# Two transformer layers: attention, layer norms and a routed mixture of experts

A Trainium2 kernel in raw Bass, and a series of changes to it. Each change is traced through the code, then its result is given.

The kernel runs two layers, each with attention, a layer norm, a sixteen-expert mixture and a second layer norm; every engine has its own program, and semaphores alone order them. The sync engine streams weights in the order of `STREAM` into the eight slots of `ring`, and for expert chunks also into a ninth place, `extra`, laid over attention buffers that are idle by then. Each of these loads first waits in `slot_free` until the bytes are free, and their readers wait for the count that `landing` computes. The experts run in eight pairs: the tensor engine gathers the rows that are copied into `XeT`, forms gate, up and down products, and `combine` adds each pair's `Yp` into PSUM banks 4 to 7. The scalar, vector and Pool engines split weights, evacuate PSUM, route tokens and build the one-hot tables, and spare rounds handle experts with more than 64 tokens.

## The inputs

The reference program's inputs, by name, type and shape:

~~~text
x: float32 [1, 256, 1024]
nsa_w_in: float32 [1, 1024, 2608]
nsa_w_out: float32 [1, 1024, 1024]
nsa_cmp_k_w1: float32 [1, 2048, 256]
nsa_cmp_k_w2: float32 [1, 256, 64]
nsa_cmp_v_w1: float32 [1, 2048, 256]
nsa_cmp_v_w2: float32 [1, 256, 64]
nsa_cmp_k_pos: float32 [1, 32, 64]
nsa_cmp_v_pos: float32 [1, 32, 64]
moba_w_in: float32 [1, 1024, 3072]
moba_w_out: float32 [1, 1024, 1024]
router_w: float32 [1024, 16]
router_bias: float32 [16]
moe_w_gate: float32 [2, 16, 1024, 512]
moe_w_up: float32 [2, 16, 1024, 512]
moe_w_down: float32 [2, 16, 512, 1024]
ln_g: float32 [2, 2, 1024]
ln_b: float32 [2, 2, 1024]
~~~

## The kernel

This version passes the check below. Parts that the changes do not touch are left out, as marked.

~~~python
from collections import namedtuple
from contextlib import ExitStack
import numpy as np
import concourse.bass as bass
from concourse import mybir
F32 = mybir.dt.float32
F32R = mybir.dt.float32r
BF16 = mybir.dt.bfloat16
I32 = mybir.dt.int32
ALU = mybir.AluOpType
ACT = mybir.ActivationFunctionType
AX = mybir.AxisListType
P = 128
D, S = 1024, 256
T = S // P
KJ = D // P
H, DH = 16, 64
G, HPG = 4, 4
UNIT = 512
NEG = -1e30
ALPHA = 4.0 ** 0.25
EPS = 1e-5
CL, CS = 32, 16
NC = (S - CL) // CS + 1
CH = 256
E, EG = 16, 4
FE = 512
FJ = FE // P
PAIRS = E // 2
SLOTS = 64
ROUNDS = S // SLOTS
WBUF = 3
SLOT = 8
DUOS = PAIRS // 2
CONST = {}
# ... lines 36 to 41 left out
NCONST = _at
def constants():
    c = np.zeros((P, NCONST), np.float32)
    def put(name, a):
        at, n = CONST[name]
        c[:a.shape[0], at:at + n] = a.reshape(a.shape[0], n)
# ... lines 48 to 55 left out
    def rope(pos):
        ang = pos.astype(f)[:, None] * inv[None, :]
        cos, sin = np.cos(ang), np.sin(ang)
        return np.concatenate([cos, cos], 1), np.concatenate([-sin, sin], 1)
    cos, sin = rope(np.arange(S))
    tiles = lambda a: a.reshape(T, P, -1).transpose(1, 0, 2)
    put("cosk", tiles(cos))
    put("sink", tiles(sin))
# ... lines 64 to 67 left out
    put("ccos", np.tile(cos, (G, 1)))
    put("csin", np.tile(sin, (G, 1)))
    m = np.full((S, CS), NEG, f)
    m[:, 0:NC] = np.where(end[None, :] <= np.arange(S)[:, None], 0.0, NEG)
    put("cmask", tiles(m))
    put("side", (p[:, None] // CS % 2 == np.arange(2)[None, :]) * 1.0)
    put("valid", tiles((np.arange(S) >= CL - 1)[:, None] * 1.0))
    put("slot", np.broadcast_to(np.arange(SLOTS) + 1, (P, SLOTS)))
    put("lower", np.broadcast_to(np.where(np.arange(EG)[None, :] < np.arange(EG)[:, None], -1.2e-38, 0.0), (P, EG, EG)))
    return c
def build(nc, x, consts, w_in0, w_out0, cmp_kw1, cmp_kw2, cmp_vw1, cmp_vw2, cmp_kpos, cmp_vpos,
          w_in1, w_out1, router_w, router_b, w_gate, w_up, w_down, ln_g, ln_b, out):
    ctx = ExitStack()
    with ctx:
        def sb(name, shape, dt=F32):
            return ctx.enter_context(nc.sbuf_tensor(name, shape, dt))
        def sem(name):
            return ctx.enter_context(nc.semaphore(name))
        ring = sb("ring", [P, SLOT, KJ * UNIT])
        wh = sb("wh", [P, WBUF, UNIT], F32R)
        wl = sb("wl", [P, WBUF, UNIT], F32R)
        cst = sb("cst", [P, NCONST])
        X = sb("X", [P, T, D])
        xh = sb("xh", [P, KJ, S], F32R)
        xl = sb("xl", [P, KJ, S], F32R)
        R2 = sb("R2", [P, T * D])
        R3 = sb("R3", [P, T * D])
        R4 = sb("R4", [P, T * D])
        R56 = sb("R56", [P, 6 * D])
        R5, R6 = R56[:, 0:3 * D], R56[:, 3 * D:6 * D]
        extra = R56[:, 2 * D:6 * D]
        small = sb("small", [P, 832])
        rw = sb("rw", [P, KJ, E])
        identb = sb("identb", [P, P], BF16)
        causalb = sb("causalb", [P, 3 * P], BF16)
        cmaskb = sb("cmaskb", [P, T, CS], BF16)
        over = sb("over", [1, 2], I32)
        ps = ctx.enter_context(nc.psum_tensor("ps", [P, 8, 512], F32))
        def const(name):
            at, n = CONST[name]
            return cst[:, at:at + n]
        ident = const("ident")
        used = [0]
        def tiny(n):
            used[0] += n
            assert used[0] <= 832
            return small[:, used[0] - n:used[0]]
        qT = R2[:, :].rearrange("p (j t) -> p j t", j=KJ)
        OT = [R6[:, 1536 + j * S:1536 + (j + 1) * S] for j in range(6)] + [R5[:, 2304 + j * S:2304 + (j + 1) * S] for j in range(2)]
        xTr = R3[:, :].rearrange("p (j t) -> p j t", j=KJ)
        Xp = [v[:, :, :].rearrange("p j t -> p (j t)").rearrange("p (a j c) -> p a j c", a=T, j=KJ) for v in (xh, xl)]
        XeT = [v[:, :].rearrange("p (j c) -> p j c", j=KJ) for v in (R2, R3)]
        stage = [R6[:, n * UNIT:(n + 1) * UNIT] for n in range(2)]
        rope_b = [R6[:, (2 + n) * UNIT:(3 + n) * UNIT] for n in range(2)]
        Pb = [R5[:, n * 768:(n + 1) * 768] for n in range(3)]
        PTb = [R6[:, n * 768:(n + 1) * 768].rearrange("p (a k) -> p a k", a=2) for n in range(2)]
        wgt = R5[:, 2048:2432].rearrange("p (j c) -> p j c", j=KJ)
        lnw = R5[:, 0:2 * D].rearrange("p (w c) -> p w c", w=2)
        stat_kv = [R5[:, n * 1024:(n + 1) * 1024].rearrange("p (m g n) -> p m g n", m=CL // 2, g=G) for n in range(2)]
        raw = R2[:, :].rearrange("p (a g u c) -> p a g u c", a=T, g=2 * G, u=2)
        hg = R4[:, D:D + CH]
        hgT = R4[:, D + 256:D + 384].rearrange("p (k c) -> p k c", k=2)
        w2 = R4[:, D + 512:D + 768].rearrange("p (w k c) -> p w k c", w=2, k=2)
        kcT = R4[:, D + 768:D + 832]
        Pc = R4[:, D:D + 512]
        vblk = R4[:, D + 512:D + 768].rearrange("p (u c) -> p u c", u=2)
        vcols = R3[:, D + 256:D + 768].rearrange("p (k u c) -> p k u c", k=2, u=2)
        PTc = R3[:, D + 256:D + 768].rearrange("p (u t) -> p u t", u=2)
        kca = R3[:, D:D + 64]
        kcb = R3[:, D + 64:D + 128]
        kcr = R3[:, D + 128:D + 256]
        hid = R4[:, 0:FE]
        sg = R4[:, FE:2 * FE]
        hT = R4[:, 2 * FE:3 * FE].rearrange("p (k c) -> p k c", k=FJ)
        Pm = wh[:, 0].rearrange("p (a e c) -> p a e c", a=T, e=4)
        GP = R4[:, 3 * FE:4 * FE].rearrange("p (a e c) -> p a e c", a=T, e=4)
        PmT = wl[:, 2].rearrange("p (b a c) -> p b a c", b=2, a=T)
        Yp = [[wh[:, 1 + w] for w in range(2)], [wl[:, w] for w in range(2)]]
        gates = tiny(T * 3 * H).rearrange("p (a h) -> p a h", a=T)
        posT = tiny(2 * 16).rearrange("p (w m) -> p w m", w=2)
        sums = tiny(12).rearrange("p (b t a) -> p b t a", b=3, t=T)
        nmax = tiny(8).rearrange("p (b a h) -> p b a h", b=2, a=T)
        coef = tiny(12).rearrange("p (b t a) -> p b t a", b=3, t=T)
        bst = tiny(T * 12).rearrange("p (a h s) -> p a h s", a=T, h=2)
        mv = tiny(T * 2).rearrange("p (a s) -> p a s", a=T)
# ... lines 153 to 163 left out
        gsel = tiny(T * EG)
        sel = tiny(T * E).rearrange("p (a e) -> p a e", a=T)
        wsum = tiny(T)
        pos = tiny(T * E).rearrange("p (a e) -> p a e", a=T)
        gate = tiny(T * E).rearrange("p (a e) -> p a e", a=T)
        slot_gate = tiny(1)
        cmax = tiny(T * H)
        csum = tiny(T * H)
        x_in, ident_in, c_in, s_in = sem("x_in"), sem("ident_in"), sem("c_in"), sem("s_in")
        landed = [[sem(f"landed{s}_{h}") for h in range(2)] for s in range(SLOT + 1)]
        w_hi, w_lo, w_used = sem("w_hi"), sem("w_lo"), sem("w_used")
        cmpw_used = sem("cmpw_used")
        bconst = sem("bconst")
        out_done = sem("out_done")
        padded, round_over = sem("padded"), sem("round_over")
        dve_step, pool_step = sem("dve_step"), sem("pool_step")
        LS = namedtuple("LS", "xt xh xt_sb proj rope_mul roped copied tr tr_copied s_done mx exp coef scaled "
                              "pt pt_sb pv ot_sb mix ln_in")
        L = LS(*(sem(n) for n in LS._fields))
        base = [LS(*[0] * len(LS._fields)),
                LS(xt=4, xh=4, xt_sb=4, proj=11, rope_mul=8, roped=8, copied=7, tr=8, tr_copied=8, s_done=16, mx=16, exp=16,
                   coef=16, scaled=16, pt=16, pt_sb=32, pv=16, ot_sb=8, mix=4, ln_in=32)]
        kcvc_t, stat_done, gelu, hg_t, hgt_sb, w2_done, kc_rope, kc_add, kct, kct_sb, v_blocks = (
            sem(n) for n in "kcvc_t stat_done gelu hg_t hgt_sb w2_done kc_rope kc_add kct kct_sb v_blocks".split())
        c_scored, c_less, c_exp, c_scaled, c_t, c_t_sb = (sem(f"cmp_{n}") for n in "scored less exp scaled t t_sb".split())
        LN = namedtuple("LN", "stats rstd x_ready")
        N = LN(*(sem(f"ln_{n}") for n in LN._fields))
        def ready(k, t, w):
            return 2 * (k * T + t) + w + 1
        RT = namedtuple("RT", "xt xt_sb logits score sel pos hot table over xp xl ln_in")
        R = RT(*(sem(f"route_{n}") for n in RT._fields))
        rbase = [RT(*[0] * len(RT._fields)), RT(xt=4, xt_sb=4, logits=T, score=T, sel=T, pos=T, hot=1, table=1, over=1,
                                               xp=2 * T, xl=2 * T, ln_in=32)]
        RD = namedtuple("RD", "gate_done up_done gathered onehot gp silu h xe xa gt gsum ht ht_sb y0 y y_hi y_lo comb")
        main = RD(*(sem(f"{n}_main") for n in RD._fields))
        XD = namedtuple("XD", "w " + " ".join(RD._fields) + " shift")
        spare = [XD(*(sem(f"{n}_more{l}") for n in XD._fields)) for l in range(2)]
        NSA_COLS = [1024, 1536, 2048, 0, 512]
        ROPE0 = [2, 0]
        ROPED = [8, 8]
        LAST = [11, 12]
        U0 = [0, 7]
        OUT = [5, 6, 13, 14]
        STREAM = ([("unit", 0), ("unit", 1), ("unit", 2), ("cmp", 0), ("cmp", 1), ("unit", 3), ("unit", 4), ("unit", 5),
                   ("unit", 6)] + [("moe", n) for n in range(6 * PAIRS)] + [("unit", u) for u in range(7, 15)]
                  + [("moe", 6 * PAIRS + n) for n in range(6 * PAIRS)])
        AT = {what: c for c, what in enumerate(STREAM)}
        LASTDOWN = 6 * PAIRS - 2
        def places_of_stream():
            slots, before, line = [], [], [(None, n) for n in range(SLOT)]
            for what in STREAM:
                if what[0] == "moe" and what[1] % (6 * PAIRS) == SLOT:
                    held, n = None, SLOT
                else:
                    if what[0] != "moe":
                        line = [x for x in line if x[1] != SLOT]
                    held, n = line.pop(0)
                slots.append(n)
                before.append(held)
                line.append((what, n))
            return slots, before
        SLOT_OF, BEFORE = places_of_stream()
        in_halves = lambda what: what[0] != "moe" or what[1] % (6 * PAIRS) >= LASTDOWN
        def in_slot(what):
            n = SLOT_OF[AT[what]]
            return ring[:, n] if n < SLOT else extra
        def landing(what, h):
            c = AT[what]
            n = sum(1 for b in range(c + 1) if SLOT_OF[b] == SLOT_OF[c] and (h == 0 or in_halves(STREAM[b])))
            return landed[SLOT_OF[c]][h], 16 * n
        def wait_consumed(eng, what):
            kind, n = what
            if kind == "cmp":
                eng.wait_ge(cmpw_used, 1)
            elif kind == "moe":
                i, k = divmod(n, 6)
                eng.wait_ge((main.gate_done, main.up_done, main.y)[k // 2], i + 1)
            elif n in OUT:
                l, w = divmod(OUT.index(n), 2)
                eng.wait_ge(L.mix, base[l].mix + T + w + 1)
            else:
                eng.wait_ge(w_lo, chunk(n, KJ - 1) + 1)
        GATES = 5 * KJ
        chunk = lambda u, j: u * KJ + j if u < 5 else GATES + 1 + (u - 7) * KJ + j
        def wait_buffer(eng, c):
            c -= WBUF
            if c < 0:
                return
            if c == GATES:
                eng.wait_ge(L.proj, 11)
                return
            l, v, j = (0, c // KJ, c % KJ) if c < GATES else (1, (c - GATES - 1) // KJ, (c - GATES - 1) % KJ)
            if j == KJ - 1:
                eng.wait_ge(L.proj, base[l].proj + 2 * (v + 1))
            else:
                eng.wait_ge(w_used, (5 * l + v) * (KJ - 1) + j + 1)
        def ropes(l, n):
            return max(0, min(n + 1 - ROPE0[l], ROPED[l]))
        def copies(l, n):
            return min(n + 1, 6) + (n >= 10) if l == 0 else max(0, n + 1 - 8)
        ITEMS = [[(jq, br, 2 * (br - 1) + jq // 4, [256 * (br - 1) + 64 * (2 * (jq // 4) + a) for a in range(2)])
                  for jq in range(H // 2) for br in (1, 2)],
                 [(j, 1, j, [128 * j + 64 * a for a in range(2)]) for j in range(H // 2)]]
        BRANCHES = [2, 1]
        block = ctx.enter_context(nc.Block())
        @block.sync
        def _(sp):
            def unit_src(u):
                if u < 5:
                    return w_in0[:, NSA_COLS[u]:NSA_COLS[u] + UNIT]
                if u < 7:
                    return w_out0[:, (u - 5) * UNIT:(u - 4) * UNIT]
                if u < 13:
                    return w_in1[:, (u - 7) * UNIT:(u - 6) * UNIT]
                return w_out1[:, (u - 13) * UNIT:(u - 12) * UNIT]
            def slot_free(what):
                if BEFORE[AT[what]]:
                    wait_consumed(sp, BEFORE[AT[what]])
                elif SLOT_OF[AT[what]] == SLOT:
                    l = what[1] // (6 * PAIRS)
                    sp.wait_ge(L.mix, base[l].mix + 2 * T)
            def load_unit(u):
                what = ("unit", u)
                slot_free(what)
                for h in range(2):
                    sp.dma_start(in_slot(what).rearrange("p (j n) -> p j n", j=KJ)[:, 4 * h:4 * h + 4],
                                 unit_src(u).rearrange("(j p) n -> p j n", p=P)[:, 4 * h:4 * h + 4]
                                 ).then_inc(landing(what, h)[0], 16)
            def load_cmp(s, w):
                what = ("cmp", s)
                slot_free(what)
                for h in range(2):
                    m = slice(8 * h, 8 * h + 8)
                    sp.dma_start(in_slot(what).rearrange("p (m n) -> p m n", m=CL // 2)[:, m],
                                 w.rearrange("(m p) n -> p m n", p=P)[:, m]).then_inc(landing(what, h)[0], 16)
            def expert_src(l, e, k):
                one = bass.ds(e, 1) if not isinstance(e, int) else slice(e, e + 1)
                if k < 2:
                    return (w_gate, w_up)[k][l, one].rearrange("a (p j) n -> p (a j n)", p=P)
                return w_down[l, one].rearrange("a (p k) n -> p (a k n)", p=P)
            def load_expert(n):
                what = ("moe", n)
                slot_free(what)
                i, k = divmod(n, 6)
                l, i = divmod(i, PAIRS)
                if in_halves(what):
                    if k == 5:
                        for h in range(2):
                            for e in range(2):
                                to = ("moe", n - 1 + e)
                                c = slice(2 * D * h, 2 * D * (h + 1))
                                sp.dma_start(in_slot(to)[:, c], expert_src(l, 2 * i + e, 2)[:, c]).then_inc(landing(to, h)[0], 16)
                    return
                sp.dma_start(in_slot(what), expert_src(l, 2 * i + k % 2, k // 2)).then_inc(landing(what, 0)[0], 16)
            def load_ln(k, signal):
                l, s = k // 2, k % 2
                sp.dma_start(lnw[:, 0], ln_g[l, s:s + 1].to_broadcast([P, D])).then_inc(signal, 16)
                sp.dma_start(lnw[:, 1], ln_b[l, s:s + 1].to_broadcast([P, D])).then_inc(signal, 16)
            def spare_rounds(rd, l):
                with sp.Fori(0, ROUNDS - 1) as rho:
                    with sp.Fori(0, PAIRS) as i:
                        experts = [sp.snap(2 * i), sp.snap(2 * i + 1)]
                        sp.wait_ge(rd.gathered, sp.snap(2 * i + 2 * PAIRS * rho + 1))
                        for k in range(3):
                            for e in range(2):
                                sp.dma_start(ring[:, 2 * k + e], expert_src(l, experts[e], k)).then_inc(rd.w, 16)
                    sp.wait_ge(rd.comb, 2 * T * PAIRS * (rho + 1))
                    sp.sem_inc(round_over, 1)
# ... lines 332 to 334 left out
            sp.dma_start(cst[:, P:], consts[:, P:]).then_inc(c_in, 16)
            for s, (w2_, pos_) in enumerate(((cmp_kw2, cmp_kpos), (cmp_vw2, cmp_vpos))):
                sp.dma_start(w2[:, s], w2_.rearrange("(k p) n -> p k n", p=P)).then_inc(s_in, 16)
                sp.dma_start(posT[:, s], pos_).then_inc(s_in, 16)
# ... lines 339 to 347 left out
            for l in range(2):
                B, C = base[l], rbase[l]
                ahead = SLOT - 2
                if l:
                    for u in range(7, 15):
                        load_unit(u)
                for n in range(ahead):
                    load_expert(6 * PAIRS * l + n)
                sp.wait_ge(L.pt, B.pt + len(ITEMS[l]))
                load_ln(2 * l, L.ln_in)
                for n in range(ahead, SLOT + 1):
                    load_expert(6 * PAIRS * l + n)
                sp.wait_ge(N.x_ready, ready(2 * l, T - 1, 1))
                load_ln(2 * l + 1, R.ln_in)
                for n in range(SLOT + 1, 6 * PAIRS):
                    load_expert(6 * PAIRS * l + n)
                sp.wait_ge(R.over, C.over + 1)
                most = sp.value_load(over[0:1, 0:1], min_val=0, max_val=S)
                with sp.If(most > SLOTS):
                    sp.wait_ge(main.comb, 2 * T * PAIRS * (l + 1))
                    spare_rounds(spare[l], l)
            for a in range(T):
                sp.wait_ge(N.x_ready, ready(3, a, 1))
                sp.dma_start(out[a * P:(a + 1) * P, :], X[:, a]).then_inc(out_done, 16)
            sp.wait_ge(out_done, 16 * T)
        def bc(ap, axis, n):
            ap = ap.unsqueeze(axis)
            shape = list(ap.shape)
            shape[axis] = n
            return ap.to_broadcast(shape)
        V = [R4[:, 0:D].rearrange("p (a c) -> p a c", a=T), R4[:, :].rearrange("p (a c) -> p a c", a=T)]
        kT = R3[:, :].rearrange("p (j t) -> p j t", t=S)
        @block.tensor
        def _(pe):
            mm, tp = nc.tensor.matmul, nc.tensor.transpose
            def transpose_tile(a, signal, bank, wait):
                for w in range(2):
                    wait(w)
                    for jj in range(4):
                        j = 4 * w + jj
                        last = tp(ps[:, bank + w, jj * P:(jj + 1) * P], X[:, a, j * P:(j + 1) * P], ident)
                    last.then_inc(signal, 1)
            def project(l, i):
                B = base[l]
# ... lines 392 to 409 left out
            def transpose_roped(l, r):
                B = base[l]
# ... lines 412 to 421 left out
            def scores(l, m):
                B = base[l]
# ... lines 424 to 440 left out
            def transpose_probs(l, m):
                B = base[l]
                pe.wait_ge(L.scaled, B.scaled + m + 1)
                if m >= 1:
                    pe.wait_ge(L.pt_sb, B.pt_sb + 2 * m)
                for a in range(2):
                    for b in range(3):
                        at = 384 * a + b * P
                        last = tp(ps[:, 4 + a, b * P:(b + 1) * P], Pb[m % 3][:, at:at + P], ident)
                last.then_inc(L.pt, 1)
            def times_v(l, m):
                B = base[l]
# ... lines 453 to 487 left out
            def compressed_probs_transposed():
                pe.wait_ge(c_scaled, 1)
                for u in range(2):
                    for t in range(T):
                        at = (t * 2 + u) * P
                        last = tp(ps[:, 7, u * S + t * P:u * S + (t + 1) * P], Pc[:, at:at + P], ident)
                last.then_inc(c_t, 1)
            def attention(l):
                n = len(ITEMS[l])
                for m in range(n + 3):
                    if m < n:
                        scores(l, m)
                    elif m < n + T:
                        pe.wait_ge(L.exp, base[l].exp + m - 1)
                        for w in range(2):
                            seed(2 * (m - n) + w, m - n, w, False)
# ... lines 504 to 513 left out
            def mix_out(l, a, w, js):
                B, u = base[l], OUT[2 * l + w]
                for j in js:
                    if a == 0 and w == 0:
                        pe.wait_ge(L.ot_sb, B.ot_sb + j + 1)
                    if a == 0 and j % 4 == 0:
                        pe.wait_ge(*landing(("unit", u), j // 4))
                    last = mm(ps[:, 2 * a + w, :], OT[j][:, a * P:(a + 1) * P],
                              in_slot(("unit", u))[:, j * UNIT:(j + 1) * UNIT],
                              start=False, stop=(j == KJ - 1), skip_group_check=True)
                if j == KJ - 1:
                    last.then_inc(L.mix, 1)
            def seed(bank, a, w, stop):
                mm(ps[:, bank, :], const("alphai"), X[:, a, w * UNIT:(w + 1) * UNIT],
                   start=True, stop=stop, skip_group_check=True)
            def logits(l, a):
                pe.wait_ge(R.xt_sb, rbase[l].xt_sb + 2 * a + 2)
                for j in range(KJ):
                    last = mm(ps[:, 7 * a, 0:E], xTr[:, j, a * P:(a + 1) * P], rw[:, j, :],
                              start=(j == 0), stop=(j == KJ - 1))
                last.then_inc(R.logits, 1)
            def count_before(a):
                before, ones = const("before"), const("ones")
                if a == 0:
                    mm(ps[:, 1, 0:E], before, sel[:, 0], start=True, stop=True).then_inc(R.pos, 1)
                    return
                mm(ps[:, 7, E:2 * E], before, sel[:, 1], start=True, stop=False)
                mm(ps[:, 7, E:2 * E], ones, sel[:, 0], start=False, stop=True)
                for b in range(T):
                    last = mm(ps[0:1, 7, 2 * E:3 * E], ones[:, 0:1], sel[:, b], start=(b == 0), stop=(b == T - 1))
                last.then_inc(R.pos, 1)
            def gather_tile(bank, js, n, a):
                for at, j in enumerate(js):
                    for k in range(2):
                        last = mm(ps[:, bank, at * n:(at + 1) * n], Xp[k][:, a, j, :],
                                  Pm[:, a].rearrange("p e c -> p (e c)")[:, 0:n],
                                  start=(at == 0 and a == 0 and k == 0), stop=(a == T - 1 and k == 1), skip_group_check=True)
                return last
            def gather(rd, bank, js, n):
                for at, j in enumerate(js):
                    for a in range(T):
                        for k in range(2):
                            last = mm(ps[:, bank, at * n:(at + 1) * n], Xp[k][:, a, j, :],
                                      Pm[:, a].rearrange("p e c -> p (e c)")[:, 0:n],
                                      start=(a == 0 and k == 0), stop=(a == T - 1 and k == 1))
                last.then_inc(rd.gathered, 1)
            def to_hidden(to, xe, at, slots, done, parts=()):
                for j in range(KJ):
                    if j % 2 == 0 and parts:
                        pe.wait_ge(*parts[j // 2])
                    for e in range(2):
                        last = mm(ps[64 * e:64 * e + 64, to, :], xe[:, j, at + 64 * e:at + 64 * e + 64],
                                  slots[e][:, j * UNIT:(j + 1) * UNIT], start=(j == 0), stop=(j == KJ - 1))
                last.then_inc(done, 1)
            def transpose_gates(rd, e0):
                for a in range(T):
                    last = tp(ps[:, 3, a * P:(a + 1) * P], GP[:, a, e0:e0 + 2].rearrange("p e c -> p (e c)"), ident)
                last.then_inc(rd.gt, 1)
            def transpose_hidden(rd):
                for k in range(FJ):
                    last = tp(ps[:, 0, k * P:(k + 1) * P], hid[:, k * P:(k + 1) * P], ident)
                last.then_inc(rd.ht, 1)
            def from_hidden(rd, slots, order, second=None):
                for n, (k, w) in enumerate(order):
                    if second and n == 4:
                        for to in second:
                            pe.wait_ge(*landing(to, 1))
                    for e in range(2):
                        at = (2 * k + w) * UNIT
                        last = mm(ps[64 * e:64 * e + 64, 2 + w, :], hT[:, k, 64 * e:64 * e + 64], slots[e][:, at:at + UNIT],
                                  start=(k == 0), stop=(k == FJ - 1))
                    if k == FJ - 1:
                        last.then_inc((rd.y0, rd.y)[w], 1)
            def combine(rd, b, counts, ws=range(2)):
                for w in ws:
                    pe.wait_ge(rd.y_lo, counts[w])
                    for a in range(T):
                        for k in range(2):
                            last = mm(ps[:, 4 + 2 * a + w, :], PmT[:, b, a, :], Yp[k][w],
                                      start=False, stop=(k == 1), skip_group_check=True)
                        last.then_inc(rd.comb, 1)
            def experts(l):
                rd = main
                pe.wait_ge(rd.onehot, DUOS * l + 1)
                for bank in range(4):
                    gather_tile(bank, (2 * bank, 2 * bank + 1), 4 * SLOTS, 1).then_inc(rd.gathered, 1)
                for i in range(PAIRS):
                    n, g = PAIRS * l + i, DUOS * l + i // 2
                    chunks = [("moe", 6 * n + k) for k in range(6)]
                    slots = [in_slot(c) for c in chunks]
                    more = i // 2 + 1 < DUOS
                    part = 2 * (i % 2)
                    for w, done in ((0, rd.gate_done), (1, rd.up_done)):
                        for e in range(2):
                            pe.wait_ge(*landing(chunks[2 * w + e], 0))
                        if w and i % 2 and more:
                            pe.wait_ge(rd.xa, 2 * g + 3)
                        to_hidden(w, XeT[i // 2 % 2], P * (i % 2), slots[2 * w:2 * w + 2], done,
                                  [((rd.xe, rd.xa)[p % 2], 2 * g + 1 + p // 2) for p in range(4)] if w == 0 and i % 2 == 0
                                  else ())
                        if w == 0:
                            pe.wait_ge(rd.gp, g + 1)
                            if i:
                                pe.wait_ge(rd.y_lo, 2 * n)
                            transpose_gates(rd, 2 * (i % 2))
                    if i == 0:
                        pe.wait_ge(R.over, rbase[l].over + 1)
                        seed(7, 1, 1, True)
                    if i:
                        combine(rd, (i - 1) % 2, (2 * n - 1, 2 * n), range(2) if more else (0,))
                    pe.wait_ge(rd.h, n + 1)
                    transpose_hidden(rd)
                    if more:
                        pe.wait_ge(rd.onehot, g + 2)
                        gather(rd, 1, (2 * part, 2 * part + 1), 4 * SLOTS)
                    else:
                        combine(rd, (i - 1) % 2, (2 * n - 1, 2 * n), (1,))
                    pe.wait_ge(rd.ht_sb, n + 1)
                    pe.wait_ge(rd.gsum, n + 1)
                    for e in range(2):
                        pe.wait_ge(*landing(chunks[4 + e], 0))
                    if i < PAIRS - 1:
                        from_hidden(rd, slots[4:6], [(k, w) for k in range(FJ) for w in range(2)])
                    else:
                        from_hidden(rd, slots[4:6], [(k, w) for h in range(2) for w in range(2) for k in (2 * h, 2 * h + 1)],
                                    chunks[4:6])
                    if more:
                        pe.wait_ge(rd.xe, 2 * g + 2 + i % 2 + 1)
                        gather(rd, 1, (2 * part + 2, 2 * part + 3), 4 * SLOTS)
                combine(rd, 1, (2 * PAIRS * (l + 1) - 1, 2 * PAIRS * (l + 1)))
            def spare_round(rd, rho):
                with pe.Fori(0, PAIRS) as i:
                    n1 = pe.snap(i + PAIRS * rho + 1)
                    pe.wait_ge(rd.onehot, n1)
                    for half_ in range(2):
# ... lines 649 to 651 left out
                    pe.wait_ge(rd.w, 96 * n1)
                    to_hidden(0, XeT[0], 0, [ring[:, 0], ring[:, 1]], rd.gate_done)
                    to_hidden(1, XeT[0], 0, [ring[:, 2], ring[:, 3]], rd.up_done)
                    pe.wait_ge(rd.gp, n1)
                    transpose_gates(rd, 0)
# ... lines 657 to 659 left out
                    pe.wait_ge(rd.ht_sb, n1)
                    from_hidden(rd, [ring[:, 4], ring[:, 5]], [(k, w) for w in range(2) for k in range(FJ)])
                    combine(rd, 0, (pe.snap(2 * i + 2 * PAIRS * rho + 1), pe.snap(2 * i + 2 * PAIRS * rho + 2)))
            pe.wait_ge(ident_in, 16)
            for l in range(2):
                B, C = base[l], rbase[l]
                for a in range(T):
                    transpose_tile(a, L.xt, 2 * a, (lambda w: pe.wait_ge(x_in, 16)) if l == 0 else
                                   (lambda w: pe.wait_ge(N.x_ready, ready(1, a, w))))
                pe.wait_ge(L.xt_sb, B.xt_sb + 4)
                project(l, 0)
                project(l, 1)
                if l == 0:
# ... lines 673 to 684 left out
                    for w in range(2):
                        for h in range(2):
                            pe.wait_ge(*landing(("cmp", w), h))
                    pe.wait_ge(stat_done, 8)
                    for m in range(CL // 2):
# ... lines 690 to 732 left out
                mix_out(l, 1, 0, range(KJ))
                transpose_tile(0, R.xt, 4, lambda w: pe.wait_ge(N.x_ready, ready(2 * l, 0, w)))
                mix_out(l, 1, 1, range(0, 4))
                logits(l, 0)
# ... lines 737 to 739 left out
                for w in range(2):
                    seed(4 + w, 0, w, True)
                transpose_tile(1, R.xt, 6, lambda w: pe.wait_ge(N.x_ready, ready(2 * l, 1, w)))
                logits(l, 1)
                pe.wait_ge(R.hot, C.hot + 1)
# ... lines 745 to 758 left out
        def _(act):
            copy = nc.scalar.copy
            def transposed(dst, a, signal, at, done):
                act.wait_ge(signal, at + 2 * a + 1)
                copy(dst[:, 0:4, a * P:(a + 1) * P], ps[:, 4 + 2 * a, :].rearrange("p (j t) -> p j t", j=4)).then_inc(done, 1)
            def split_hi(u, j):
                c = chunk(u, j)
                if j % 4 == 0:
                    act.wait_ge(*landing(("unit", u), j // 4))
                wait_buffer(act, c)
                copy(wh[:, c % WBUF], in_slot(("unit", u))[:, j * UNIT:(j + 1) * UNIT]).then_inc(w_hi, 1)
            def tr_copy(l, r):
                B = base[l]
# ... lines 772 to 781 left out
            def copy_rows(rd, xe, bank, js, n):
                copy(xe[:, js.start:js.stop, 0:n], ps[:, bank, :].rearrange("p (j c) -> p j c", c=n)).then_inc(rd.xa, 1)
            def silu(rd):
                nc.scalar.activation(sg, ps[:, 0, :], ACT.Silu).then_inc(rd.silu, 1)
            def scale_y(rd, w):
                nc.scalar.activation(Yp[0][w], ps[:, 2 + w, :], ACT.Copy, scale=slot_gate).then_inc(rd.y_hi, 1)
# ... lines 788 to 817 left out
            for l in range(2):
                B, C = base[l], rbase[l]
# ... lines 820 to 861 left out
                    def values(c):
                        act.wait_ge(L.proj, B.proj + 9 + c)
                        copy(V[1][:, c % 2, (c // 2) * UNIT:(c // 2 + 1) * UNIT], ps[:, c % 4, :]).then_inc(L.copied, 1)
# ... lines 865 to 893 left out
                def rows_hi(a, w):
                    c = slice(64 * w, 64 * w + 64)
                    act.wait_ge(N.x_ready, ready(2 * l, a, w))
                    copy(Xp[0][:, a, :, c], X[:, a].rearrange("p (c j) -> p j c", j=KJ)[:, :, c]).then_inc(R.xp, 1)
# ... lines 898 to 913 left out
        def _(pool):
            tt = nc.gpsimd.tensor_tensor
            steps = [0]
            def step(ins):
                steps[0] += 1
                ins.then_inc(pool_step, 1)
                pool.wait_ge(pool_step, steps[0])
            def weigh(rd, e0, n):
                return tt(GP[:, :, 0:n], Pm[:, :, 0:n], bc(gate[:, :, e0], 3, SLOTS), ALU.mult).then_inc(rd.gp, 1)
            def experts(l):
                rd = main
                for g in range(DUOS):
                    n = DUOS * l + g
                    pool.wait_ge(rd.onehot, n + 1)
                    if g:
                        pool.wait_ge(rd.gt, 2 * n)
                    weigh(rd, slice(4 * g, 4 * g + 4), 4)
            def spare_round(rd, rho):
                with pool.Fori(0, PAIRS) as i:
                    pool.wait_ge(rd.onehot, pool.snap(i + PAIRS * rho + 1))
                    weigh(rd, bass.ds(2 * i, 2), 2)
# ... lines 935 to 938 left out
            for l in range(2):
                B, C = base[l], rbase[l]
# ... lines 941 to 977 left out
        def _(dve):
# ... lines 979 to 981 left out
            def step(ins):
                steps[0] += 1
                ins.then_inc(dve_step, 1)
                dve.wait_ge(dve_step, steps[0])
            def transposed(dst, a, signal, at, done):
                dve.wait_ge(signal, at + 2 * a + 2)
                copy(dst[:, 4:8, a * P:(a + 1) * P], ps[:, 5 + 2 * a, :].rearrange("p (j t) -> p j t", j=4)).then_inc(done, 1)
            def mask_copies():
                dve.wait_ge(c_in, 16)
                copy(identb[:, :], ident).then_inc(bconst, 1)
                nc.vector.memset(causalb[:, P:2 * P], 0.0)
                copy(causalb[:, :].rearrange("p (b k) -> p b k", b=3)[:, 0:3:2], bc(const("causal"), 1, 2)).then_inc(bconst, 1)
                copy(cmaskb[:, :, :], const("cmask").rearrange("p (t k) -> p t k", t=T)).then_inc(bconst, 1)
            def split_x(l, a):
                for w in range(2):
                    n = 2 * a + w
                    dve.wait_ge(L.xh, base[l].xh + n + 1)
                    j, t = slice(4 * w, 4 * w + 4), slice(a * P, (a + 1) * P)
                    tt(xl[:, j, t], ps[:, n, :].rearrange("p (j t) -> p j t", j=4), xh[:, j, t], ALU.subtract).then_inc(L.xt_sb, 1)
            def split_lo(u, j):
                c = chunk(u, j)
                dve.wait_ge(w_hi, c + 1)
                tt(wl[:, c % WBUF], in_slot(("unit", u))[:, j * UNIT:(j + 1) * UNIT], wh[:, c % WBUF], ALU.subtract).then_inc(w_lo, 1)
            def windows(w, gp):
                dve.wait_ge(s_in, 112)
# ... lines 1007 to 1016 left out
            def rope(l, r):
                B = base[l]
# ... lines 1019 to 1031 left out
                else:
                    src, to, to_b = (v.rearrange("p (h c) -> p h c", h=nh) for v in (src, to, to_b))
                rope_mul(src, to, to_b, cos, sin).then_inc(L.rope_mul, 1)
            def rope_mul(src, to, to_b, cos, sin):
                def like(v, m):
                    for n in src.shape[1:-1]:
                        v = v.unsqueeze(1)
                    return v.to_broadcast(list(src.shape[:-1]) + [m])
                tt(to, src, like(cos, DH), ALU.mult)
                tt(to_b[..., 0:32], src[..., 32:64], like(sin[:, 0:32], 32), ALU.mult)
                return tt(to_b[..., 32:64], src[..., 0:32], like(sin[:, 32:64], 32), ALU.mult)
            def attention_max(l, m):
                B = base[l]
                dve.wait_ge(L.s_done, B.s_done + m + 1)
                b = 2 * (m % 2)
                for t in range(T):
                    last = nc.vector.tensor_reduce(nmax[:, m % 2, t, :], ps[:, b:b + 2, t * P:t * P + (t + 1) * P],
                                                   AX.X, ALU.max, negate=True)
                last.then_inc(L.mx, 1)
            def compressed_less_max():
                dve.wait_ge(c_scored, 1)
                scores_ = ps[:, 6:8, 0:T * P].rearrange("p a (k n) -> p a k n", n=CS)
                pairs = lambda v: v.rearrange("p (k a) -> p a k", a=2)
                step(nc.vector.tensor_reduce(pairs(cmax), scores_, AX.X, ALU.max, negate=True))
                tt(Pc.rearrange("p (k a n) -> p a k n", a=2, n=CS), scores_, bc(pairs(cmax), 3, CS), ALU.add
                   ).then_inc(c_less, 1)
# ... lines 1058 to 1067 left out
            def compressed_copy():
                dve.wait_ge(c_t, 1)
                copy(PTc, ps[:, 7, :].rearrange("p (u t) -> p u t", u=2)).then_inc(c_t_sb, 1)
            def coefficients(l, m):
                B = base[l]
# ... lines 1073 to 1084 left out
            def half_stats(t, w, bank, signal, n):
                dve.wait_ge(signal, n)
                return nc.vector.bn_stats(bst[:, t, w, :], ps[:, bank + w, :])
            def layer_norm(k, t, bank, ln_in, ln_n):
                step(nc.vector.bn_aggr(mv[:, t], bst[:, t].rearrange("p w s -> p (w s)")))
                ts(ve[:, t:t + 1], mv[:, t, 1:2], EPS, None, ALU.add).then_inc(N.stats, 1)
                dve.wait_ge(ln_in, ln_n)
                for w in range(2):
# ... lines 1093 to 1104 left out
            def ranks(v, n, out_):
                c1 = cg[:, 0:n * EG * EG].rearrange("p (g i j) -> p g i j", i=EG, j=EG)
                low = bc(const("lower").rearrange("p (i j) -> p i j", i=EG), 1, n)
                step(tt(c1, bc(v, 2, EG), bc(v, 3, EG), ALU.subtract))
                step(tt(c1, c1, low, ALU.is_gt))
                step(nc.vector.tensor_reduce(out_, c1, AX.X, ALU.add))
# ... lines 1111 to 1121 left out
            def gate_values(C, a):
                dve.wait_ge(R.sel, C.sel + a + 1)
                w = ch[:, 0:E]
                step(tt(w, sc[:, a], sel[:, a], ALU.mult))
                step(nc.vector.tensor_reduce(wsum[:, a:a + 1], w, AX.X, ALU.add))
                step(nc.vector.reciprocal(wsum[:, a:a + 1], wsum[:, a:a + 1]))
                return ts(gate[:, a], w, wsum[:, a:a + 1], None, ALU.mult)
            def places(C, a):
                dve.wait_ge(R.pos, C.pos + a + 1)
                step(stt(pos[:, a], ps[:, 1, 0:E] if a == 0 else ps[:, 7, E:2 * E], 1.0, sel[:, a], ALU.add, ALU.mult))
            def one_hot_tile(a):
                return tt(Pm[:, a, 0:4], bc(const("slot"), 1, 4), bc(pos[:, a, 0:4], 2, SLOTS), ALU.is_equal)
            def one_hot(rd, e0, n):
                return tt(Pm[:, :, 0:n], bc(bc(const("slot"), 1, n), 1, T), bc(pos[:, :, e0], 3, SLOTS), ALU.is_equal
                          ).then_inc(rd.onehot, 1)
            def copy_rows(rd, xe, bank, js, n):
                copy(xe[:, js.start:js.stop, 0:n], ps[:, bank, :].rearrange("p (j c) -> p j c", c=n)).then_inc(rd.xe, 1)
            def hidden(rd):
                by_row = lambda v: v.rearrange("p (c k) -> p k c", k=FJ)
                tt(hid.rearrange("p (k c) -> p k c", k=FJ), by_row(sg), by_row(ps[:, 1, :]), ALU.mult).then_inc(rd.h, 1)
            def copy_hidden(rd):
                copy(hT, ps[:, 0, :].rearrange("p (k c) -> p k c", k=FJ)).then_inc(rd.ht_sb, 1)
            def slot_tables(rd, b):
                gt = ps[:, 3, 0:T * P]
                ts(PmT[:, b], gt.rearrange("p (a c) -> p a c", a=T), 0.0, None, ALU.is_gt)
                nc.vector.tensor_reduce(slot_gate, gt, AX.X, ALU.add).then_inc(rd.gsum, 1)
            def rest_y(rd, w):
                stt(Yp[1][w], ps[:, 2 + w, :], slot_gate, Yp[0][w], ALU.mult, ALU.subtract).then_inc(rd.y_lo, 1)
# ... lines 1150 to 1175 left out
            def spare_round(rd, rho):
                ts(pos, pos, float(-SLOTS), None, ALU.add).then_inc(rd.shift, 1)
                with dve.Fori(0, PAIRS) as i:
                    n1 = dve.snap(i + PAIRS * rho + 1)
# ... lines 1180 to 1193 left out
            for l in range(2):
                B, C = base[l], rbase[l]
# ... lines 1196 to 1284 left out
def kernel(**inputs):
# ... lines 1286 to 1302 left out
    for name, v in arrays.items():
        v = np.ascontiguousarray(v)
        feed[f"in_{name}"] = v
        args.append(nc.dram_tensor(f"in_{name}", v.shape, mybir.dt.from_np(v.dtype), kind="ExternalInput").ap())
    args.append(nc.dram_tensor("out", (S, D), F32, kind="ExternalOutput").ap())
# ... lines 1308 to 1311 left out
~~~

## The check

Each version is built for the chip and then run in the instruction-level simulator with its race detector on. The run must end, and the outputs must be finite and agree with the reference within bounds. A version can fail by a data race (a PSUM bank conflict among them), a semaphore race, a deadlock, NaN or inf, wrong values, a read of memory that it has not written, or a refusal by the build. The simulator fills memory that was never written with NaN and refuses most reads of bytes that still belong to an earlier tile.

## Change 1, to the kernel above

~~~diff
--- before.py
+++ after.py
@@ -277,11 +277,8 @@
                     return w_in1[:, (u - 7) * UNIT:(u - 6) * UNIT]
                 return w_out1[:, (u - 13) * UNIT:(u - 12) * UNIT]
             def slot_free(what):
-                if BEFORE[AT[what]]:
-                    wait_consumed(sp, BEFORE[AT[what]])
-                elif SLOT_OF[AT[what]] == SLOT:
-                    l = what[1] // (6 * PAIRS)
-                    sp.wait_ge(L.mix, base[l].mix + 2 * T)
+                if AT[what] >= SLOT:
+                    wait_consumed(sp, STREAM[AT[what] - SLOT])
             def load_unit(u):
                 what = ("unit", u)
                 slot_free(what)
~~~

The change makes `slot_free` wait for the chunk `SLOT` places earlier in `STREAM`, in place of the chunk recorded in `BEFORE` or `L.mix`. Two things are to be checked: whether that wait covers every earlier reader and writer of the bytes being loaded, `extra` included, and whether each wait on the sync queue can be met without a load queued behind it, such as `load_ln`.

`slot_free` now calls `wait_consumed(sp, STREAM[AT[what] - SLOT])`. In each layer expert chunk n from 9 on replaces chunk n - 9 and waits for chunk n - 8, read in the same or a later phase. `gate_done`, `up_done` and `y` rise on matmuls, which the Trainium skill's TensorE page says complete in program order, so the older reader has finished. Units 7 to 11 replace chunks 39 to 43 and wait for 40 to 44. The other loads into `ring` wait as before. For `extra`, chunk 7 on the same queue has already waited for `L.mix` at `base[l].mix + T + w + 1`, base plus 4, which is the removed `2 * T`. The bytes are free.

Chunk 8 waits for `gate_done` of pair 0 ahead of `load_ln(2 * l + 1, R.ln_in)`. That product needs chunks 0 and 1, among the first `ahead` = 6 loads, and norm 2l, whose `load_ln(2 * l, L.ln_in)` precedes chunk 6. The later `load_ln` serves the norm after the experts. From chunk 9 on, consuming chunk n - 8 needs no chunk beyond n - 7, already queued. Every wait can be met.

Verdict: it passes the check.

Result: the version passed the check.

## Change 2, to the kernel above

~~~diff
--- before.py
+++ after.py
@@ -140,7 +140,7 @@
         sg = R4[:, FE:2 * FE]
         hT = R4[:, 2 * FE:3 * FE].rearrange("p (k c) -> p k c", k=FJ)
         Pm = wh[:, 0].rearrange("p (a e c) -> p a e c", a=T, e=4)
-        GP = R4[:, 3 * FE:4 * FE].rearrange("p (a e c) -> p a e c", a=T, e=4)
+        GP = R6[:, 0:512].rearrange("p (a e c) -> p a e c", a=T, e=4)
         PmT = wl[:, 2].rearrange("p (b a c) -> p b a c", b=2, a=T)
         Yp = [[wh[:, 1 + w] for w in range(2)], [wl[:, w] for w in range(2)]]
         gates = tiny(T * 3 * H).rearrange("p (a h) -> p a h", a=T)
~~~

The change moves `GP` from the last quarter of `R4` to the first 512 columns of `R6`. Two things are to be checked: whether the attention views of those columns, `stage[0]` and `PTb[0]`, are finished with before `weigh` writes `GP`, and whether the expert chunks held in `extra` share no bytes with `GP` while either is live.

`stage[0]` is `R6[:, 0:512]` and `PTb[0]` is `R6[:, 0:768]`. `weigh` waits for `rd.onehot`, which the vector engine raises after building `Pm` from `pos`. `pos` rests on `logits`, and on the tensor queue `logits` stands behind `mix_out`, which waits for `L.ot_sb` up to `B.ot_sb + j + 1` for j = 7. All eight `OT` tiles exist by then, so the attention views are finished with. The first place holds.

`extra` is `R56[:, 2 * D:6 * D]`, columns 2048 to 6143, and `R6` starts at column 3072. The new `GP` is therefore columns 3072 to 3583, which are columns 1024 to 1535 of `extra`. Chunk 8, the up weights of expert 2, is loaded there once `L.mix` reaches `base[l].mix + 2 * T`. Its landing is awaited by the tensor engine in pair 1; in layer 0 the Pool engine's `experts` waits only for `rd.onehot` at 1 before `weigh` writes the same bytes for duo 0. No line orders the two writes. Whichever is later destroys the other: gates replace up weights, or weights are transposed as gates. It is a data race.

Verdict: it fails with a data race.

Result: the version failed with a data race.

~~~text
RaceCondition: Single-core race (core 0)
WRITE(R56) without proper synchronization with prior op WRITE(R56) that updates landed8_0 to 16, but this WRITE only waited on landed8_0 >= 0. The prior op is SDMA packets on HWDGE queue of SP (qSPDynamicHW) engines 0,1,2,3,4,5,6,7,8,9,10,11,12,13,14,15 (#38 on engine 0).
Prior Instruction I-101 :  SP DMACopy wait:S[mix]>=4 out=[dt.float32@R56_set+2048:[[6144, 128], [1, 4096]]] in=[dt.float32@in_w_up_set+1048576:[[4096, 128], [1, 4096]]] queue=qSPDynamicHW mode=Copy oob_is_err=True cce_op=AluOpType.bypass single_packet=False ant_dge_precooked=True  update:S[landed8_0]+=16
[cut]
~~~

## Change 3, to the kernel above

~~~diff
--- before.py
+++ after.py
@@ -620,7 +620,7 @@
                         pe.wait_ge(R.over, rbase[l].over + 1)
                         seed(7, 1, 1, True)
                     if i:
-                        combine(rd, (i - 1) % 2, (2 * n - 1, 2 * n), range(2) if more else (0,))
+                        combine(rd, (i - 1) % 2, (2 * n - 1, 2 * n))
                     pe.wait_ge(rd.h, n + 1)
                     transpose_hidden(rd)
                     if more:
~~~

The change makes the `combine` call ahead of the `rd.h` wait in `experts` cover both halves for every pair after the first. Two things are to be checked: whether each half of each pair's `Yp` is added to its PSUM bank exactly once, and whether the increments of `rd.comb` per layer equal the `2 * T * PAIRS` that its waits assume.

`more` is `i // 2 + 1 < DUOS`, false for i = 6 and 7. There the first call now covers both halves, and the `else` branch still runs `combine(rd, (i - 1) % 2, (2 * n - 1, 2 * n), (1,))`. `Yp` still holds pair i - 1, because `from_hidden` for pair i comes later. Half 1 of pairs 5 and 6 is thus added twice to banks 5 and 7. That is a value fault, visible only when outputs are compared.

Each half of `combine` adds T = 2 to `rd.comb`. In layer 0, i = 1 to 5 give 20, i = 6 and 7 give 6 each, and the call after the loop makes 36, not 32. Bank 4's final addition used to be increment 29 and is now increment 33; 29 is reached at i = 7. `half_stats` waits for a count and reads `ps[:, bank + w, :]`, so the count that meant bank 4 was complete lets the vector engine read it while the last `combine`, released through `y_lo`, writes it. The Trainium skill's PSUM page calls this a bank collision. It precedes any output, so it is met first.

Verdict: it fails with a data race.

Result: the version failed with a data race.

~~~text
PsumBankConflict: PSUM bank conflict (core 0): DVE READ(ps) and the earlier PE WRITE(ps) both use PSUM bank 4, partitions 0-31, and nothing orders them: the earlier instruction is PE instruction #1390 and engine DVE is only synchronized with PE instructions through #1388. Two engines may not access one 2048-byte PSUM bank within the same 32-partition quadrant at the same time, reads included and whether or not their bytes overlap (here partitions 0-127 on PE and 0-127 on DVE): the bank is one single-ported RAM per partition and the hardware does not arbitrate. On trn2 the NEFF runs to completion and NRT reports TRAINIUM_NC_ERROR_TYPE_PSUM_COLLISION (NRT_EXEC_COMPLETED_WITH_ERR, code 1004), a colliding read can return corrupted data and a colliding Activation or DVE write is mostly dropped; measured for every pairing of a PE write, an Activation read or write and a DVE read or write in one block, clean across quadrants and across banks. Order the two with a semaphore wait, or put them on different banks. (neuron-cc's scheduler fences such pairs, in a pass concourse does not run; Tile serializes the accesses to each PSUM bank.)
[cut]
~~~
